# A change to a kernel

A Trainium2 kernel in raw Bass. Each change is traced through the code before it is run; then its result is given, and at the end why.

## The inputs

From the reference program:

~~~python
D_MODEL = 1024
BATCH = 1
SEQ = 256
DEPTH = 2
GRID_W = 64
CTX_LEN = 256
EPS = 1e-6
POOL_WINDOWS = (2, 4, 8, 16)
POOL_GROUPS = 4
POOL_GROUP_DIM = D_MODEL // 16
POOL_WIDTH = POOL_GROUPS * POOL_GROUP_DIM
SGU_CHUNK = 128
SGU_HEADS = 4
SGU_HEAD_DIM = D_MODEL // 16
SGU_WIDTH = SGU_HEADS * SGU_HEAD_DIM
NA_HEAD_DIM = 64
NA_HEADS = D_MODEL // 128
NA_WIDTH = NA_HEADS * NA_HEAD_DIM
NA_KH = 8
NA_KW = 16
ROPE_THETA = 10000.0
N_BRANCH = 3
D_FF = 4 * D_MODEL
P_END = POOL_WIDTH
U_END = P_END + SGU_WIDTH
VS_END = U_END + SGU_WIDTH
Q_END = VS_END + NA_WIDTH
K_END = Q_END + NA_WIDTH
V_END = K_END + NA_WIDTH
PROJ_COLS = V_END + N_BRANCH * D_MODEL
SPLIT_POINTS = (P_END, U_END, VS_END, Q_END, K_END, V_END)
N_MIXERS = 3
D_FF_2 = 4 * D_MODEL
NORM_EPS = 1e-6
ROPE_BASE = 10000.0
A_HEADS = 8
A_DQK = D_MODEL // (2 * A_HEADS)
A_DV = D_MODEL // A_HEADS
A_CHUNK = 128
A_IN = 2 * A_HEADS * A_DQK + A_HEADS * A_DV + D_MODEL + 4 * A_HEADS
SWA_HEADS = 16
def setup_inputs(seed=0):
    out = dict(first_inputs(seed))
    for name, value in second_inputs(seed + 1).items():
        if name != "x":
            out[name + "_2"] = value
    return out
def setup_inputs(seed=0):
    import zlib
    import numpy as np
    out = dict(_drawn_inputs(seed))
    spreads = {}
    factors = {'na_rpb': 7.042,
     'norm_mix_2': 6.592,
     'norm_ffn_2': 4.599,
     'mlstm_head_norm_2': 8.0,
     'swa_sink_2': 8.0,
     'final_norm_2': 2.797}
    for name, (base, spread) in spreads.items():
        noise = np.random.default_rng([zlib.crc32(name.encode()), seed]).standard_normal(out[name].shape)
        drawn = base * np.exp(spread * noise) if base else spread * noise
        out[name] = jnp.asarray(drawn.astype(out[name].dtype))
    for name, factor in factors.items():
        out[name] = (out[name] * factor).astype(out[name].dtype)
    return out
~~~

## The kernel

This version passes the check below. Parts that the changes do not touch are left out, as marked.

~~~python
from contextlib import ExitStack
import numpy as np
import concourse.bass as bass
from concourse import mybir
F32 = mybir.dt.float32
F32R = mybir.dt.float32r
ALU = mybir.AluOpType
ACT = mybir.ActivationFunctionType
AX_X = mybir.AxisListType.X
P = 128
D = 1024
KC = D // P
# ... lines 13 to 19 left out
HD = 64
# ... lines 21 to 43 left out
def make_plan():
# ... lines 45 to 56 left out
            n["u"] += 1
    def phase(kind, tiles=(), units=0, mods=(), per=1, twice=(), at=None, splits=0, extra=None, banks=(0, 1, 2, 3), halves=(), spread=False, **kw):
        ph = dict(kind=kind, norm=n["norm"], head=n["head"], x=n["x"], s=n["s"], u=n["u"], mu=n["mu"], **kw)
        mods = list(mods)
        steps, rest = [], None
        for i, e in enumerate(tiles):
            st = dict(i=i, s=n["s"] if e is not None else None, u=n["u"], units=e or 0, mods=[], modu=None, modkey=None, parts=[], late=False,
                      half=i in halves, extra=(extra or {}).get(i, ()))
            n["s"] += e is not None
            add_units((e or 0) + len(st["extra"]), banks)
            if at is None or i in at:
                count = 2 if i in twice else per
                st["mods"], mods = mods[:count], mods[count:]
            st["parts"] = [(key, range(2 if spread else 4)) for key in st["mods"]]
            if rest is not None:
                st["parts"].append((rest, range(2, 4)))
            rest = st["mods"][-1] if spread and st["mods"] else None
            full = [key for key, ks in st["parts"] if key[2] and ks[-1] == 3]
            assert len(full) < 2 or kind == "mod0"
            if full:
                st["modu"], st["modkey"] = n["mu"], full[0]
                n["mu"] += 1
            steps.append(st)
        assert not mods and rest is None
        add_units(units, banks)
        n["x"] += splits
        ph.update(steps=steps, end=n["u"])
        if kind == "to_h":
            hunits[:] = [st["u"] + c for st in steps for c in range(st["units"])]
        if kind == "norm":
            ph["hunits"] = list(hunits)
            ph["squares"] = {0: "first", 4: "joined"}.get(n["norm"], "layer")
            ph["sq"], ph["sq7"], ph["nrm"] = n["sq"], n["sq7"], n["nrm"]
            n["nrm"] += KC * ph["passes"]
            n["sq"] += ph["squares"] != "first"
            n["sq7"] += ph["squares"] != "first"
        phases.append(ph)
        return ph
    def blocks(layer, first, last):
        return [(layer, b, half) for b in range(first, last) for half in range(2)]
    small = {4: (("pool", 0), ("pool", 1)), 5: (("wp", 0), ("wp", 1), ("rope", 0), ("rope", 1)),
             6: (("rope", 2), ("rope", 3), ("sgu", 0), ("sgu", 1)), 7: (("rope", 4), ("rope", 5)),
             8: (("rope", 6), ("rope", 7))}
    phase("mod0", tiles=(None,) * 4, mods=blocks(0, 1, 2) + blocks(0, 0, 1) + blocks(0, 2, 4), per=2,
          layer=0, cols=ALL)
    for layer in range(4):
        block, l = layer // 2, layer % 2
        cols = ALL if l == 0 else LAT
        nt = cols // P
        base = dict(layer=layer, block=block, l=l, cols=cols)
        phase("aux", **base)
        passes = 2 if l == 1 else 1
        phase("norm", final=False, which=0, width=ALL, passes=passes, splits=KC * passes, **base)
# ... lines 110 to 125 stand in the diff
            phase("to_h", tiles=(2,) * 4, src="m", gate=2, name="m_out", **base)
        else:
            turns = lambda *cs: tuple(("rope", c) for c in cs)
            phase("s_in", tiles=(2, 2, 2, 4, 2), extra={2: turns(0, 1), 3: turns(8, 9), 4: turns(2, 3)}, **base)
            phase("s_heads", tiles=(2,), extra={0: turns(4, 5, 6, 7)}, banks=(0,), **base)
            n["head"] += 8
            k = n["turn"] % 4
            phase("to_h", tiles=(2,) * 4, src="attn", gate=2, name="s_out",
                  banks=tuple((2, 3, 0, 1)[(j - k) % 4] for j in range(4)), **base)
        phase("norm", final=False, which=1, width=cols, passes=1, splits=KC, **base)
        n["norm"] += 1
        spread = layer == 1
        in_ff1, at1, in_ff2, at2 = {
            0: (blocks(0, 10, 12) + blocks(1, 0, 8), range(16), blocks(1, 8, 12) + blocks(2, 2, 5) + blocks(2, 0, 2), range(16)),
            1: (blocks(2, 5, 7) + [(2, 7, 0)], range(1, 15, 3), [(2, 7, 1)] + blocks(2, 8, 9), range(0, 9, 4)),
            2: (blocks(2, 10, 12) + blocks(3, 0, 6), range(16), blocks(3, 6, 12), range(12)),
            3: ((), (), (), ())}[layer]
        phase("ff1", tiles=(2,) * 16, mods=in_ff1, at=at1, twice=(3, 7, 11, 15) if layer == 0 else (), spread=spread, **base)
        phase("to_h", tiles=((0,) * 7 + (4,)) * 2, splits=16, mods=in_ff2, at=at2, twice=(2, 6) if layer == 0 else (), spread=spread, src="ff", gate=5, name="ff2", **base)
        if layer == 0:
            phases[-1]["steps"][-1]["late"] = True
        if layer == 3:
            phase("norm", final=True, which=2, width=LAT, passes=1, **base)
            n["norm"] += 1
    return phases, bank_of, nth
def build(nc, io):
    plan, bank_of, nth = make_plan()
    ctx = ExitStack()
    with ctx:
        def sb(name, shape, dtype=F32):
            return ctx.enter_context(nc.sbuf_tensor(name, shape, dtype))
        def sem(name):
            return ctx.enter_context(nc.semaphore(name))
        ring = sb("ring", [P, SLOTS, TILE])
        w_h = sb("w_h", [P, 2, TILE], F32R)
        w_l = sb("w_l", [P, 2, TILE], F32R)
        h = sb("h", [P, KC, ALL])
        with nc.sbuf_tensor("hid", [P, 32, 512], F32) as hid:
            pass
        m_h = sb("m_h", [P, KC, 512], F32R)
        m_l = sb("m_l", [P, KC, 512], F32R)
        big = sb("big", [P, 16, 512])
        a_h = sb("a_h", [P, KC, 512], F32R)
        a_l = sb("a_l", [P, KC, 512], F32R)
        bias = sb("bias", [P, 2, 512])
        windows = sb("windows", [P, MH, RPB_WIN])
        with nc.sbuf_tensor("x0_h", [P, 4, 512], F32R) as x0_h, nc.sbuf_tensor("x0_l", [P, 4, 512], F32R) as x0_l:
            pass
        mask_r = x0_l[:, 3, :].rearrange("p (q n) -> p q n", q=2)
        ident_r = x0_l[:, 2, LAT:LAT + P]
        work = sb("work", [P, 6, 1024])
        scr = work[:, 1:3, :].rearrange("p b (q n) -> p b q n", q=2)
        pt = work[:, 0:4:3, :].rearrange("p b (q k n) -> p b q k n", q=2, k=4)
# ... lines 179 to 215 left out
        win = hid[:, 4:8, :].rearrange("p a n -> p (a n)").rearrange("p (k g n) -> p k g n", k=2, g=4)
# ... lines 217 to 221 left out
        loge = hid[:, 0:8, :]
        hs = hid[:, 8:16, :]
# ... lines 224 to 255 left out
        s_xh = sem("input_rounded")
        s_xl = sem("input_split")
# ... lines 258 to 350 left out
        for ph in plan:
# ... lines 352 to 365 left out
            elif kind == "post":
# ... lines 367 to 407 left out
        tiles, split_raw, mod_raw = [], {}, {}
# ... lines 409 to 413 left out
        def push_mods(mods):
            for key in mods:
# ... lines 416 to 433 left out
        for ph in plan:
            for st in ph["steps"]:
                if ph["kind"] != "mod0":
                    push_mods(st["mods"])
# ... lines 438 to 447 left out
        for ph in plan:
# ... lines 449 to 472 left out
        for ph in plan:
# ... lines 474 to 519 left out
        def hidden_pair(g):
            if g == 0:
                return x0_h[:, :, :], x0_l[:, :, :]
            return tuple(x[:, 4 * (g % 2):4 * (g % 2) + 4, :] for x in (a_h, a_l))
        def hidden_free(ph, g):
            return release[ph["steps"][max(g - 2, 0)]["s"] - (1 if g < 3 else 0)]
# ... lines 526 to 535 left out
        for ph in plan:
# ... lines 537 to 540 left out
        before = None
        for ph in plan:
            for st in ph["steps"]:
                for key in st["mods"]:
# ... lines 545 to 558 left out
        def _(sp):
# ... lines 560 to 570 left out
            def load_cond(ph):
                if ph["name"] == "m_out":
                    sp.wait_ge(s_mpt, 4 * MH)
                else:
                    sp.wait_ge(s_xl, ph["x"])
# ... lines 576 to 617 left out
            for ph in plan:
                kind = ph["kind"]
                if kind == "load_ctx":
                    sp.wait_ge(s_xl, ph["x"])
# ... lines 622 to 624 left out
                for st in ph["steps"]:
                    for key in st["mods"]:
# ... lines 627 to 644 left out
        def _(pe):
# ... lines 646 to 660 left out
            def fm(st, u, w, c, src, n, ks=range(KC), wait_input=None):
                out = bank(u)[:, 0:n]
                for k in ks:
                    if k == KC // 2:
                        second_half(st)
                    if wait_input is not None:
                        pe.wait_ge(s_xl, wait_input + k + 1)
# ... lines 668 to 687 left out
            def first_tiles(need, *tiles):
                ws = [tile(st) for st, _ in tiles]
                outs = [[bank(st["u"] + j)[:, 0:form.get("n", 256)] for j in range(st["units"])] for st, form in tiles]
                def chunk(i, k):
                    st, form = tiles[i]
                    kw = dict(skip_group_check=True)
                    pe.wait_ge(s_xh, need + k + 1)
# ... lines 695 to 700 left out
                    pe.wait_ge(s_xl, need + k + 1)
# ... lines 702 to 717 left out
            def row_products(st):
                for key in st["mods"]:
# ... lines 720 to 725 left out
            def turn_rows(st):
                b = st["mods"][-1][1]
# ... lines 728 to 802 left out
            for ph in plan:
# ... lines 804 to 838 left out
                elif kind == "b1_in":
# ... lines 840 to 845 left out
                    for i, st in list(enumerate(steps))[1 + ph["l"]:]:
                        w, u = tile(st), st["u"]
                        if i == 5:
                            pe.wait_ge(s_xl, ph["x"])
# ... lines 850 to 869 left out
                elif kind in ("mix", "post"):
# ... lines 871 to 962 left out
                elif kind == "to_h" and ph["src"] != "ff":
                    for i, st in enumerate(ph["steps"]):
# ... lines 965 to 967 left out
                        if ph["src"] == "m" and i == 0:
                            for ks in (range(0, 3), range(3, 8)):
                                if ks[0]:
                                    mean_square(MH - 1)
                                for k in ks:
                                    if k == KC // 2:
                                        second_half(st)
                                    pe.wait_ge(s_xl, ph["x"] - KC + k + 1)
# ... lines 976 to 987 left out
                elif kind == "to_h":
                    for i in range(2):
                        u = ph["steps"][8 * i + 7]["u"]
                        for kb in range(8):
# ... lines 992 to 994 left out
                            pe.wait_ge(s_xl, ph["x"] + g + 1)
                            for c in range(4):
                                out = (bank(u + c) if kb == 0 else PS[:, bank_of[u + c], :])[:, 0:cols]
                                for k in range(4):
                                    if k == 2:
                                        second_half(st)
                                    mm = product(out, [view4(x)[:, k, P * c:P * c + P] for x in w],
                                                 [x[:, k, 0:cols] for x in hidden_pair(g)], kb == 0 and k == 0,
# ... lines 1003 to 1036 left out
                elif kind == "m_heads":
# ... lines 1038 to 1040 left out
                    def qk(b):
# ... lines 1042 to 1045 left out
                        base = HD * (hh % 2)
                        nc.tensor.matmul(PS[:, 3 + b % 2, 0:ALL - c0],
                                         mq[base:base + HD, hh // 2, P * qt:P * qt + P],
                                         mk[base:base + HD, hh // 2, c0:ALL], start=True, stop=True).then_inc(s_qk, 1)
# ... lines 1050 to 1120 left out
                elif kind == "s_heads":
                    x0, p0 = ph["head"], ph["head"]
                    def pair_scores(v):
                        ch, qt = v // 2, v % 2
                        pe.wait_ge(s_rot, ch + 3)
                        if v >= 2:
                            pe.wait_ge(s_exp, x0 + v - 1)
# ... lines 1128 to 1136 left out
                    def pair_turn(v):
                        pe.wait_ge(s_probd, v + 1)
                        if v:
                            pe.wait_ge(s_pta, x0 + v)
# ... lines 1141 to 1145 left out
                    def pair_values(p):
                        pe.wait_ge(s_pta, x0 + 2 * p + 2)
# ... lines 1148 to 1181 left out
                    for v in range(16):
# ... lines 1183 to 1188 left out
                        if v == 15:
                            pe.wait_ge(s_exp, x0 + 16)
# ... lines 1191 to 1196 left out
        def _(act):
# ... lines 1198 to 1230 left out
            def round_hidden(ph, g):
# ... lines 1232 to 1235 left out
                if g:
                    act.wait_ge(*hidden_free(ph, g))
                nc.scalar.activation(hidden_pair(g)[0][:, :, 0:cols],
                                     hid[:, 4 * (g % 8):4 * (g % 8) + 4, 0:cols], ACT.Copy).then_inc(s_xh, 1)
            def rounded_norm(ph, j):
# ... lines 1241 to 1245 left out
                ins.then_inc(s_xh, 1)
# ... lines 1247 to 1254 left out
            for ph in plan:
# ... lines 1256 to 1327 left out
                elif kind == "ff1":
                    for i, st, u in steps_of(ph):
                        for c in range(2):
                            copy_unit(u + c, hid[:, 2 * i + c, 0:cols], slice(0, cols), ACT.Relu)
                        if i == 12:
                            round_hidden(ph, 0)
                elif kind == "to_h" and ph["src"] == "ff":
# ... lines 1335 to 1397 left out
                elif kind == "post":
                    def round_y(c):
# ... lines 1400 to 1403 left out
                        nc.scalar.activation((m_h if c < 4 else a_h)[:, c, 0:cols], yT[:, c, 0:cols], ACT.Copy,
                                             scale=0.5).then_inc(s_xh, 1)
# ... lines 1406 to 1443 left out
                elif kind == "m_heads":
# ... lines 1445 to 1480 left out
                    def round_out(hh):
                        act.wait_ge(s_hn, hh + 1)
                        nc.scalar.activation(m_h[:, hh, :], hs[:, hh, :], ACT.Copy).then_inc(s_xh, 1)
# ... lines 1484 to 1528 left out
                elif kind == "s_heads":
                    x0, p0 = ph["head"], ph["head"]
                    def pair_exps(v):
                        act.wait_ge(s_nm, x0 + v + 1)
                        if v >= 3:
                            act.wait_ge(s_tr, x0 + v - 2)
# ... lines 1535 to 1538 left out
                    def pair_turned(v):
                        p, qt = v // 2, v % 2
                        act.wait_ge(s_tr, x0 + v + 1)
# ... lines 1542 to 1561 left out
        def _(dve):
# ... lines 1563 to 1573 left out
            def split_w(n):
# ... lines 1575 to 1577 left out
                for i, c in enumerate(split_cols(n)):
# ... lines 1579 to 1581 left out
                    V.tensor_tensor(w_l[:, n % 2, c], ring[:, slot_of[split_raw[n]], c],
                                    w_h[:, n % 2, c].bitcast(F32), ALU.subtract).then_inc(s_wl, 1)
            def split_half(n, i):
# ... lines 1585 to 1587 left out
                V.tensor_tensor(w_l[:, n % 2, c], ring[:, slot_of[split_raw[n]], c],
                                w_h[:, n % 2, c].bitcast(F32), ALU.subtract).then_inc(s_wl, 1)
# ... lines 1590 to 1633 left out
                        out = dots
                        if dotted[0]:
                            dve.wait_ge(s_dve, dotted[0])
                    ins = V.tensor_tensor_reduce(out, w[:, j, :], silu_now[:, v, :], 1.0, 0.0, ALU.mult, ALU.add,
                                                 mod[:, layer % 2, 4 * b + 2 * half + j, v:v + 1])
                    if i == 2 * nv - 1:
                        ins.then_inc(s_mtile, 1)
                    elif v < nv - 1:
                        steps[0] += 1
                        dotted[0] = steps[0]
                        ins.then_inc(s_dve, 1)
            def mod_columns(st):
                if st["modu"] is None:
                    return
                layer, b, _ = st["modkey"]
                nv, mu = mod_vectors(st["modkey"]), st["modu"]
                if by_dots(st["modkey"]):
                    dve.wait_ge(s_mtile, mod_count[st["modkey"]])
                else:
                    dve.wait_ge(s_mcsum, summed[mu])
                m = mod[:, layer % 2, :, :]
                b0 = V_BMOD + 48 * layer + 4 * b
                sums = m[:, 4 * b:4 * b + 4, 0:nv]
                if st["modkey"] in by_pe:
                    src = PS[:, 2 + b // 2, 0:8].rearrange("p (c n) -> p c n", n=2)
                elif by_dots(st["modkey"]):
                    src = sums
                else:
                    for v in range(nv):
                        ins = V.tensor_reduce(sums[:, :, v], PS[:, 6 + v, :].rearrange("p (c n) -> p c n", n=P),
                                              AX_X, ALU.add)
                    step(ins)
                    src = sums
                ins = V.tensor_tensor(sums, src, vec[:, b0:b0 + 4].unsqueeze(2).broadcast_to([P, 4, nv]), ALU.add)
                if b in (3, 9):
                    which = 0 if b == 3 else 1
                    vg = (V_N1, V_N2)[which]
                    step(ins)
                    out = gain[:, layer % 2, which, :, 0:nv]
                    step(V.tensor_scalar(out, m[:, 24 * which + 8:24 * which + 16, 0:nv], 1.0, None, ALU.add))
                    ins = V.tensor_tensor(out, out, vec[:, vg + KC * layer:vg + KC * layer + KC]
                                          .unsqueeze(2).broadcast_to([P, KC, nv]), ALU.mult)
                ins.then_inc(s_mcol, 1)
            def steps_of(ph):
                for i, st in enumerate(ph["steps"]):
                    if split_before_mods(ph, st):
                        split_w(st["s"] + 1)
                    for key, ks in st["parts"] if not st["late"] else ():
                        last = [None, None] if ks[0] == 0 else last
                        mod_tile(key, st, last, ks)
                    split_w(st["s"] + 1)
                    yield i, st, st["u"]
                    if not st["late"]:
                        mod_columns(st)
# ... lines 1688 to 1693 stand in the diff
                cs = aux[:, A_ROPE:A_ROPE + 512].rearrange("p (s n) -> p s n", s=2)
                cos, sin = tiles_of(cs[:, 0, :]), tiles_of(cs[:, 1, :])
                if ph["block"] == 0 and c < 4:
                    cos, sin = cos[:, :, ::-1], sin[:, :, ::-1]
                x, tmp = tiles_of(rope_chunk(ph, c)), pt[:, 1, 0, 0:2, :]
                dve.wait_ge(s_unit, u + 1)
                V.tensor_tensor(tmp, tiles_of(PS[:, bank_of[u], 0:LAT]), sin, ALU.mult)
                step(V.tensor_tensor(x, x, cos, ALU.mult))
                V.tensor_tensor(x, x, tmp, ALU.add).then_inc(s_free[bank_of[u]], 1)
                wait_unit(dve, u)
            def sine_part(u, r):
                dve.wait_ge(s_unit, u + 1)
                if r >= 2:
                    dve.wait_ge(s_rot, r - 1)
                V.tensor_tensor(turned[:, r % 2, :], PS[:, bank_of[u], 0:LAT], aux[:, A_ROPE + LAT:A_ROPE + 2 * LAT],
                                ALU.mult).then_inc(s_free[bank_of[u]], 1)
            def weighted_square(c):
                x = h[:, c, 0:LAT]
                if c == KC - 1:
                    out, done = nrm[:, 0, 0:LAT], s_sq7
                else:
                    out, done = (weighted[c % 3] if c else ssum[:, 0:LAT]), s_wsq
                    if c >= 4:
                        dve.wait_ge(s_wadd, c - 3)
                V.scalar_tensor_tensor(out=out, in0=x, scalar=final_w[:, c:c + 1], in1=x, op0=ALU.mult, op1=ALU.mult
                                       ).then_inc(done, 1)
            def scaled(ph, j):
                k, parts = norm_item(ph, j)
                if j >= 2:
                    dve.wait_ge(s_xl, ph["x"] + j - 1)
                for s, c in parts:
                    ins = V.scalar_tensor_tensor(out=nrm[:, j % 2, c], in0=h[:, k, c],
                                                 scalar=gain[:, ph["layer"] % 2, ph["which"], k, s:s + 1],
                                                 in1=rs[:, c], op0=ALU.mult, op1=ALU.mult)
                ins.then_inc(s_nrm, 1)
            def rest_norm(ph, j):
                k, parts = norm_item(ph, j)
                dve.wait_ge(s_xh, ph["x"] + j + 1)
                for s, c in parts:
                    ins = V.scalar_tensor_tensor(
                        out=a_l[:, k, c], in0=nrm[:, j % 2, c],
                        scalar=mod[:, ph["layer"] % 2, 24 * ph["which"] + k, s:s + 1],
                        in1=a_h[:, k, c].bitcast(F32), op0=ALU.add, op1=ALU.subtract)
                ins.then_inc(s_xl, 1)
            def context_norm(ph, chunks):
                for j in chunks[::2]:
                    scaled(ph, KC + j)
                    scaled(ph, KC + j + 1)
                    rest_norm(ph, KC + j)
                    rest_norm(ph, KC + j + 1)
            def normed_gate_input(ph):
                nt = ph["cols"] // P
                for tt in range(nt):
                    wait_unit(dve, ph["steps"][2]["u"] + tt)
# ... lines 1748 to 1752 left out
                step(V.tensor_tensor(x, x, total.unsqueeze(2).broadcast_to([P, nt, 256]), ALU.subtract))
# ... lines 1754 to 1758 left out
            def small_unit(ph, u, what, c):
# ... lines 1760 to 1763 left out
                elif what == "wp":
                    dve.wait_ge(s_unit, u + 1)
                    v = V_PS + 2 * ph["l"] + c
                    src, hi = PS[:, bank_of[u], 0:cols], m_h[:, c, 0:cols]
                    step(V.tensor_scalar(hi, src, vec[:, v:v + 1], None, ALU.mult))
                    V.scalar_tensor_tensor(out=m_l[:, c, 0:cols], in0=src, scalar=vec[:, v:v + 1],
                                           in1=hi.bitcast(F32), op0=ALU.mult, op1=ALU.subtract
                                           ).then_inc(s_free[bank_of[u]], 1)
                else:
                    dve.wait_ge(s_unit, u + 1)
                    x, hi = uT[:, c, 0:cols], m_h[:, 2 + c, 0:cols]
                    step(V.tensor_tensor(x, PS[:, bank_of[u], 0:cols], x, ALU.mult))
                    step(V.tensor_copy(hi, x))
                    V.tensor_tensor(m_l[:, 2 + c, 0:cols], x, hi.bitcast(F32), ALU.subtract
# ... lines 1778 to 1784 left out
            for ph in plan:
                kind, u = ph["kind"], ph["u"]
                cols = ph.get("cols")
                if kind == "mod0":
                    b1, b0, b2, b3 = ph["steps"]
                    for key in b1["mods"]:
                        mod_tile(key, b1, [None, None])
                    mod_tile(b3["mods"][0], b3, [None, None])
                    mod_columns(b1)
                    mod_tile(b3["mods"][1], b3, [None, None])
# ... lines 1795 to 1846 left out
                elif kind == "mix":
# ... lines 1848 to 1879 left out
                    def out(i):
# ... lines 1881 to 1884 left out
                        hi, lo = m_h[:, 4 + pair, qs], m_l[:, 4 + pair, qs]
                        step(V.tensor_copy(hi, src))
                        V.tensor_tensor(lo, src, hi.bitcast(F32), ALU.subtract).then_inc(s_o, 1)
# ... lines 1888 to 1902 left out
                    for i in range(n):
                        g, r = divmod(i, per)
                        if i >= 1:
                            out(i - 1)
                        probs_t(i)
                        if i + 1 < n:
                            rowmax(i + 1)
                        if per == 4 and r == 0:
                            split_w(s0 + 3 * g + 1)
                        if r == per - 3 or (per == 2 and r == 0):
                            split_w(s0 + 3 * g + 2)
                        if i + 1 < n:
                            inverse(i + 1)
                        if r == per - 2:
                            branches(g, 0)
                            split_w(s0 + 3 * g + 3)
                            branches(g, 1)
                        if per == 2 and r == 1:
                            split_w(s0 + 3 * g + 4)
                    split_w(s0 + 13)
                    out(n - 1)
                elif kind == "post":
                    def rest_y(c):
                        dve.wait_ge(s_xh, ph["x"] + c + 1)
                        hi, lo = ((m_h, m_l) if c < 4 else (a_h, a_l))
                        V.scalar_tensor_tensor(out=lo[:, c, 0:cols], in0=yT[:, c, 0:cols], scalar=0.5,
                                               in1=hi[:, c, 0:cols].bitcast(F32), op0=ALU.mult, op1=ALU.subtract
                                               ).then_inc(s_xl, 1)
                    def gate_unit(c):
                        return ph["steps"][c // 2 - 1]["u"] + c % 2 if c >= 2 else ph["u"] - 2 + c
                    for i, st, u in steps_of(ph):
                        if i == 4:
                            rest_y(0)
                            rest_y(1)
                        for j in range(4 if i >= 3 else 0):
                            c = 4 * (i - 3) + j
                            wait_unit(dve, gate_unit(c))
                            dve.wait_ge(s_unit, u + j + 1)
                            gt, y = gate_a[:, c, 0:cols], yT[:, c, 0:cols]
                            V.scalar_tensor_tensor(out=gt, in0=gt, scalar=1.0, in1=PS[:, bank_of[u + j], 0:cols],
                                                   op0=ALU.add, op1=ALU.mult).then_inc(s_free[bank_of[u + j]], 1)
                            if c >= 4:
                                wait_unit(dve, u + j)
                                dve.wait_ge(s_ys, KC * ph["l"] + c + 1)
                                V.tensor_tensor(y, y, gt, ALU.add).then_inc(s_y47, 1)
                                rest_y(c - 2)
                    rest_y(6)
                    rest_y(7)
                elif kind == "to_h":
                    dve.wait_ge(s_mcol, mod_unit_of[ph["layer"], 2 * ph["gate"] + 1] + 1)
                    if ph["src"] == "m":
                        dve.wait_ge(s_hfin, KC)
                    if ph["src"] == "ff" and ph["layer"] == 1:
                        fin = vec[:, V_FIN:V_FIN + KC]
# ... lines 1957 to 1962 stand in the diff
                            for s, cc in segs(cols):
                                ins = V.scalar_tensor_tensor(
                                    out=h[:, c, cc], in0=PS[:, bank_of[u + j], cc],
                                    scalar=mod[:, ph["layer"] % 2, 8 * ph["gate"] + c, s:s + 1],
                                    in1=h[:, c, cc], op0=ALU.mult, op1=ALU.add)
                            ins.then_inc(s_free[bank_of[u + j]], 1)
                            if ph["src"] == "ff" and ph["layer"] == 1:
                                wait_unit(dve, u + j)
                                weighted_square(c)
                            elif c == KC - 1:
                                wait_unit(dve, u + j)
                                V.tensor_tensor(nrm[:, 0, 0:cols], h[:, c, 0:cols], h[:, c, 0:cols], ALU.mult
                                                ).then_inc(s_sq7, 1)
                            if st["late"]:
                                key = st["parts"][-1][0]
                                last = [None, None] if j == 0 else last
                                mod_tile(key, st, last, range(j, j + 1))
                elif kind == "ff1":
                    for _ in steps_of(ph):
                        pass
                elif kind == "m_in":
                    def scan_rows(d):
                        wait_unit(dve, ph["u"])
                        li, lf, B = G[:, 2 * d, :], G[:, 2 * d + 1, :], Bc[:, d, :]
                        dve.wait_ge(s_ga, d + 1)
                        step(V.tensor_scalar(lf, lf, 0.0, None, ALU.min))
                        step(V.tensor_tensor(lf, lf, B, ALU.subtract))
                        if d == 0:
                            parts = (slice(LAT, ALL), slice(0, LAT))
                            last = (slice(ALL - 1, ALL), None)
                        else:
                            parts = (slice(ALL - 1, LAT - 1, -1), slice(LAT - 1, None, -1))
                            last = (slice(LAT, LAT + 1), None)
                        ini = 0.0
                        for pr, la in zip(parts, last):
                            step(V.tensor_tensor_scan(B[:, pr], one_row[:, pr], lf[:, pr], ini, ALU.mult, ALU.add))
                            ini = None if la is None else B[:, la]
                        step(V.tensor_tensor(li, li, B, ALU.subtract))
                        M = lf
                        ini = 0.0
                        for pr, la in zip(parts, last):
                            step(V.tensor_tensor_scan(M[:, pr], li[:, pr], li[:, pr], ini, ALU.max, ALU.max))
                            ini = None if la is None else M[:, la]
                        ins = V.tensor_tensor(B, B, M, ALU.add)
                        if d == 1:
                            ins.then_inc(s_gd, 1)
                        else:
                            step(ins)
                    def gate_columns():
                        dve.wait_ge(s_cols, 1)
                        src = PS[:, 5, :].rearrange("p (w t g n) -> p w t g n", w=2, t=4, g=2, n=32)
                        for what in range(2):
                            for d in range(2):
# ... lines 2016 to 2027 left out
                elif kind == "m_heads":
# ... lines 2029 to 2043 left out
                    for b in range(n):
# ... lines 2045 to 2048 left out
                        x0, x1 = mbuf(b)[:, 0, 0:nk], mbuf(b)[:, 1, 0:nk]
                        dve.wait_ge(s_qk, b + 1)
                        for d, x in enumerate((x0, x1)):
# ... lines 2052 to 2065 left out
                        V.scalar_tensor_tensor(out=x0, in0=x1, scalar=rc[:, 1:2], in1=x0, op0=ALU.mult, op1=ALU.add
# ... lines 2067 to 2100 left out
                elif kind == "s_heads":
                    x0, p0 = ph["head"], ph["head"]
                    def pair_max(v):
                        m = nmax[:, v % 4, :]
                        dve.wait_ge(s_sc, x0 + v + 1)
# ... lines 2106 to 2109 left out
                    def pair_inverse(v):
                        r = rsum[:, v % 4, :]
                        dve.wait_ge(s_exp, x0 + v + 1)
# ... lines 2113 to 2119 left out
                    def pair_out(p):
                        dve.wait_ge(s_pv, p0 + p + 1)
                        src, hi = PS[:, 1, 0:LAT], m_h[:, p, 0:LAT]
                        step(V.tensor_copy(hi, src))
                        V.tensor_tensor(m_l[:, p, 0:LAT], src, hi.bitcast(F32), ALU.subtract).then_inc(s_o, 1)
# ... lines 2125 to 2139 left out
                        if v in (8, 10):
                            split_half(ph["s"] + 2, v // 2 - 4)
                    pair_out(7)
        @block.gpsimd
        def _(pool):
            pool.wait_ge(s_const, CONST)
            pool.wait_ge(s_ctxld, 32)
            steps = [0]
            squared = []
            def square(ph, k):
                if ph["squares"] == "joined":
                    if 0 < k < KC - 1:
                        pool.wait_ge(s_wsq, k + 1)
                        if k > 1:
                            pool.wait_ge(s_wadd, k - 1)
                        x = ssum[:, 0:LAT]
                        nc.gpsimd.tensor_tensor(x, x, weighted[k % 3], ALU.add
                                                ).then_inc(s_wadd if k < KC - 2 else s_sq, 1)
                elif ph["squares"] == "layer" and k < KC - 1:
                    wait_unit(pool, ph["hunits"][k])
                    add_square(k, slice(0, ph["width"]), s_sq if k == KC - 2 else None)
            def final_latents(ph):
                lat = [h[:, k, 0:LAT] for k in range(KC)]
                def step(ins):
                    steps[0] += 1
                    ins.then_inc(s_pool, 1)
                    pool.wait_ge(s_pool, steps[0])
                pool.wait_ge(s_xl, ph["x"])
                step(nc.gpsimd.tensor_tensor(fin_sum, lat[0], lat[0], ALU.mult))
                for k in range(1, KC):
                    step(nc.gpsimd.tensor_tensor(fin_sq[k % 2], lat[k], lat[k], ALU.mult))
                    ins = nc.gpsimd.tensor_tensor(fin_sum, fin_sum, fin_sq[k % 2], ALU.add)
                    if k < KC - 1:
                        step(ins)
                    else:
                        ins.then_inc(s_fsum, 1)
                pool.wait_ge(s_frs, 1)
                for x in lat:
                    ins = nc.gpsimd.tensor_tensor(x, x, fin_rs, ALU.mult)
                step(ins)
                for k, x in enumerate(lat):
                    nc.gpsimd.tensor_scalar(x, x, vec[:, V_FIN + k:V_FIN + k + 1], None, ALU.mult).then_inc(s_hfin, 1)
            def add_square(k, c, last=None):
                x = h[:, k, c]
                if k == 0:
                    steps[0] += 1
                    nc.gpsimd.tensor_tensor(ssum[:, c], x, x, ALU.mult).then_inc(s_pool, 1)
                    return
                steps[0] += 1
                nc.gpsimd.tensor_tensor(sqb[:, k % 2, c], x, x, ALU.mult).then_inc(s_pool, 1)
                pool.wait_ge(s_pool, steps[0])
                ins = nc.gpsimd.tensor_tensor(ssum[:, c], ssum[:, c], sqb[:, k % 2, c], ALU.add)
                if last is None:
                    steps[0] += 1
# ... lines 2194 to 2208 stand in the diff
                if kind == "norm":
                    for k in range(KC):
                        if k not in squared:
                            square(ph, k)
                    squared.clear()
                elif kind == "ff1":
                    for i in range(32):
                        wait_unit(pool, ph["steps"][i // 2]["u"] + i % 2)
# ... lines 2217 to 2226 stand in the diff
                                pool.wait_ge(*release[ph["steps"][0]["s"]])
                            add_square(g - 1, slice(LAT, ALL), s_sqctx if g == KC else None)
                        if 10 <= g < 14:
                            square(plan[plan.index(ph) + (1 if ph["layer"] == 3 else 2)], g - 10)
                            squared.append(g - 10)
                elif kind == "mix":
                    n = len(ph["heads"])
                    lat0, per = n - 8, n // 4
                    def mask_bias(i):
                        pair, qt = (i - lat0) // 2, (i - lat0) % 2
                        if i >= lat0 + 2:
                            pool.wait_ge(s_nm, ph["head"] + i - 1)
                        c = slice(LAT * qt, LAT * qt + LAT)
                        for a in range(2):
                            window = windows[:, 2 * pair + a, :]
                            shifted = bass.AP(window.tensor, window.offset + 2 * RPB_W * (1 - qt),
                                              [list(window.ap[0]), [RPB_W, 4], [1, GRID]])
                            ins = nc.gpsimd.tensor_tensor(
                                bias[:, a, c].rearrange("p (i c) -> p i c", i=4), shifted,
                                aux[:, A_MASK + LAT * qt:A_MASK + LAT * qt + LAT].rearrange("p (i c) -> p i c", i=4), ALU.add)
                        ins.then_inc(s_bias, 1)
                    def add_sgu(c):
                        wait_unit(pool, ph["steps"][3 * (c // 2) + 2]["u"] + 2 * (c % 2) + 1)
                        y = yT[:, c, 0:cols]
                        nc.gpsimd.tensor_tensor(y, y, gate[:, 2 + c % 2, 0:cols], ALU.add).then_inc(s_ys, 1)
                    pool.wait_ge(s_mcol, ph["mu"])
                    pool.wait_ge(s_aux, AUX_LANDED[ph["layer"]])
                    pool.wait_ge(s_winld, 32 * (ph["l"] + 1))
                    mask_bias(lat0)
                    mask_bias(lat0 + 1)
                    for i in range(-1, n):
                        if lat0 + 2 <= i + 3 < n:
                            mask_bias(i + 3)
                        if i >= 0 and i % per == per - 2:
                            add_sgu(2 * (i // per))
                            add_sgu(2 * (i // per) + 1)
                elif kind == "post":
                    for c in range(4):
                        wait_unit(pool, ph["steps"][3]["u"] + c)
                        pool.wait_ge(s_ys, KC * ph["l"] + c + 1)
                        y = yT[:, c, 0:cols]
                        nc.gpsimd.tensor_tensor(y, y, gate_a[:, c, 0:cols], ALU.add).then_inc(s_y03, 1)
                elif kind == "m_in":
                    final_latents(ph)
                elif kind in ("s_in", "s_heads"):
                    pool.wait_ge(s_aux, AUX_LANDED[3])
                    for st in ph["steps"]:
                        for e, (_, c) in enumerate(st["extra"]):
                            r, x = rotation(c), rope_chunk(ph, c)
                            wait_unit(pool, st["u"] + st["units"] + e)
                            steps[0] += 1
                            nc.gpsimd.tensor_tensor(x, x, aux[:, A_ROPE:A_ROPE + LAT], ALU.mult).then_inc(s_pool, 1)
                            pool.wait_ge(s_pool, steps[0])
# ... lines 2280 to 2309 left out
def shape_constants():
# ... lines 2311 to 2314 left out
    for base in (0, HD):
        for j in range(HD // 2):
            lo, hi = base + 2 * j, base + 2 * j + 1
            rot[hi, 0, lo] = -1.0
            rot[lo, 0, hi] = 1.0
            lo, hi = base + j, base + j + HD // 2
            rot[hi, 1, lo] = -1.0
            rot[lo, 1, hi] = 1.0
# ... lines 2323 to 2341 left out
    for g, w in enumerate((2, 4, 8, 16)):
        lo, hi = np.clip(t - w // 2, 0, LAT), np.clip(t + w - w // 2, 0, LAT)
        inside = (t[:, None] >= lo[None, :]) & (t[:, None] < hi[None, :])
        win[g] = np.where(inside, 1.0 / (hi - lo)[None, :].astype(np.float32), 0.0) - np.eye(LAT)
# ... lines 2346 to 2395 left out
~~~

## The check

Each version is built for the chip and then run in the instruction-level simulator with its race detector on. The run must end, and the outputs must be finite and agree with the reference within bounds. A version can fail by a data race, a semaphore race, a deadlock, NaN or inf, wrong values, a read of memory that it has not written, or a refusal by the build. The simulator fills memory that was never written with NaN and refuses most reads of bytes that still belong to an earlier tile.

## Change 1, to the kernel above

~~~diff
--- before.py
+++ after.py
@@ -110,16 +110,16 @@
         n["norm"] += 1
         if block == 0:
             phase("b1_in", tiles=(nt, 2, nt, 2, 2, 2, 2, 4, 4), extra=small,
-                  mods=blocks(0, 4, 6) if l == 0 else (), at=(1, 2, 7, 8), **base)
+                  mods=blocks(0, 4, 8) if l == 0 else (), at=range(1, 9), **base)
             if layer == 1:
                 phase("load_ctx", block=1)
             heads = ([("ctx", h) for h in range(8)] if l == 0 else []) + [("lat", h) for h in range(8)]
             phase("mix", tiles=(2, 2, 4) * 4 + (2,), halves=(2, 5, 8, 11), banks=(0, 1, 2), heads=heads, **base)
             n["head"] += len(heads)
-            phase("post", tiles=(2, 2, 2, 4, 4), splits=KC, mods=blocks(0, 6, 8) + [(0, 8, 0)] if l == 0 else (),
+            phase("post", tiles=(2, 2, 2, 4, 4), splits=KC, mods=blocks(0, 8, 9) if l == 0 else (),
                   heads=heads, **base)
             phase("to_h", tiles=(2,) * 4, src="y", gate=2, name="w_o",
-                  mods=[(0, 8, 1)] + blocks(0, 9, 10) if l == 0 else (), **base)
+                  mods=blocks(0, 9, 10) if l == 0 else (), **base)
         elif l == 0:
             phase("m_in", tiles=(1,) + (2,) * 4 + (4,), halves=(0,), mods=blocks(2, 9, 10), at=(3, 4), **base)
             phase("m_heads", tiles=(2, 4, 2, 4, 2, 4, 2), banks=(0, 1, 2), splits=KC, **base)
@@ -1688,6 +1688,13 @@
             def rest_x(n, lo, x, hi):
                 dve.wait_ge(s_xh, n + 1)
                 V.tensor_tensor(lo, x, hi.bitcast(F32), ALU.subtract).then_inc(s_xl, 1)
+            def rest_hidden(ph, g):
+                cols = ph["cols"]
+                dve.wait_ge(s_xh, ph["x"] + g + 1)
+                dve.wait_ge(*hidden_free(ph, g))
+                hi, lo = (x[:, :, 0:cols] for x in hidden_pair(g))
+                V.tensor_tensor(lo, hid[:, 4 * (g % 8):4 * (g % 8) + 4, 0:cols], hi.bitcast(F32), ALU.subtract
+                                ).then_inc(s_xl, 1)
             def rotate(ph, u, c):
                 def tiles_of(y):
                     return y.rearrange("p (q n) -> p q n", n=P)
@@ -1957,6 +1964,8 @@
                         step(V.tensor_tensor(final_w[:, :], fin, fin, ALU.mult))
                         step(V.tensor_scalar(final_w[:, :], final_w[:, :], EPS, None, ALU.add))
                     for i, st, u in steps_of(ph):
+                        if ph["src"] == "ff" and i + 1 < 16:
+                            rest_hidden(ph, i + 1)
                         for j in range(st["units"]):
                             c = (2 * i + j) if ph["src"] != "ff" else 4 * (i // 8) + j
                             dve.wait_ge(s_unit, u + j + 1)
@@ -2194,15 +2203,11 @@
                     ins.then_inc(s_pool, 1)
                 else:
                     ins.then_inc(last, 1)
-            def rest_hidden(ph, g):
-                x0 = ph["x"]
+            def first_rest_hidden(ph):
                 cols = ph["cols"]
-                pool.wait_ge(s_xh, x0 + g + 1)
-                if g:
-                    pool.wait_ge(*hidden_free(ph, g))
-                hi, lo = (x[:, :, 0:cols] for x in hidden_pair(g))
-                nc.gpsimd.tensor_tensor(lo, hid[:, 4 * (g % 8):4 * (g % 8) + 4, 0:cols],
-                                        hi.bitcast(F32), ALU.subtract).then_inc(s_xl, 1)
+                pool.wait_ge(s_xh, ph["x"] + 1)
+                hi, lo = (x[:, :, 0:cols] for x in hidden_pair(0))
+                nc.gpsimd.tensor_tensor(lo, hid[:, 0:4, 0:cols], hi.bitcast(F32), ALU.subtract).then_inc(s_xl, 1)
             for ph in plan:
                 kind, u = ph["kind"], ph["u"]
                 cols = ph.get("cols")
@@ -2217,10 +2222,9 @@
                         x = hid[:, i, 0:cols]
                         nc.gpsimd.tensor_tensor(x, x, x, ALU.mult).then_inc(s_ff, 1)
                         if i == 27:
-                            rest_hidden(ph, 0)
+                            first_rest_hidden(ph)
                 elif kind == "to_h" and ph["src"] == "ff":
                     for g in range(1, 16):
-                        rest_hidden(ph, g)
                         if ph["layer"] == 1 and g < 9:
                             if g == 1:
                                 pool.wait_ge(s_ctxld, 48)
~~~

### Trace

1. The diff, hunk by hunk.
 - Plan: for layer 0, `b1_in` takes `blocks(0, 4, 8)` at steps 1 to 8. `post` takes `blocks(0, 8, 9)` and the `w_o` phase takes `blocks(0, 9, 10)`. This touches the mod tiles, `mu` counts, ring order and `s_mcol`.
 - DVE gains `rest_hidden(ph, g)`, which reads `hid` and `hi`, writes `lo` and increments `s_xl`.
 - DVE calls `rest_hidden(ph, i + 1)` in each ff2 step with `i + 1 < 16`.
 - Pool's helper becomes `first_rest_hidden`, for g = 0 only, on the `x0_h`/`x0_l` pair.
 - Pool calls it at `i == 27` of ff1, and the call for g = 1..15 is removed.

2. Key count. The old plan gave `b1_in` 4 keys, `post` 4 + 1 = 5, and `w_o` 1 + 2 = 3, for a total of 12. The new plan gives 8, 2 and 2, also 12. `range(1, 9)` is eight steps with `per=1`, so `assert not mods and rest is None` holds. The order stays (4,0), (4,1), ... (9,1). For l = 1 the tuple is empty and nothing is taken.

3. Full keys. With `spread` false each part has `range(4)`, so a key is full when `key[2]` is 1. In `b1_in` these fall on steps 2, 4, 6 and 8; in `post` and `w_o` on step 1. There is one per step, so `len(full) < 2` holds. The `to_h` consumer waits for `mod_unit_of[layer, 2*gate+1]`, block 5 for gate 2. That block is now finished at step 4 of `b1_in`, well before `w_o`. Blocks 6 to 9 feed the second norm, and block 9 is still finished in step 1 of `w_o`.

4. Does any step of `b1_in` lack service for a mod key? DVE's `steps_of` is generic, but the `b1_in` body on DVE and part of the one on PE are left out. PE walks `list(enumerate(steps))[1 + ph["l"]:]`, which includes steps 1 to 8 for l = 0. Nothing printed limits the keys to steps 1, 2, 7 and 8. Pool in `mix` waits on `s_mcol >= ph["mu"]`, and that value follows the plan. No fault is shown here.

5. Buffers of the moved subtraction. `hidden_pair(1)` is `a_h[:, 4:8]`, `hidden_pair(2)` is `a_h[:, 0:4]`, and g = 3 reuses the halves of g = 1. For g = 3, `hidden_free` gives `release[steps[1]["s"]]`, the tile in which PE read g = 1. For g = 15 it gives step 13, which read g = 13. For g = 1 and 2 it is `steps[0]["s"] - 1`, the last ff1 tile. `hi` is covered by `s_xh >= x + g + 1`. The data are ordered for every g.

6. Operand legality. `lo` and `hi` are F32R, `hi` is bitcast to F32, and `hid` is F32, all in SBUF and starting at partition 0. The same operation form stands in `split_w` on DVE. It fits VectorE.

7. Can DVE hang? At step i it waits for ACT's round of g = i + 1, which needs PE to have released step i - 1. It also waits for `hidden_free(i + 1)`, again step i - 1. PE's step i - 1 needs the rest for g = i - 1, issued by DVE at step i - 2, so nothing circles. First trip, i = 0: the wait is on the last ff1 tile, whose weight split DVE has already issued. Middle trip, i = 7: `rest_hidden(8)` stands before the four PSUM units of step 7 and needs only step 6. Last trip, i = 15: no call. In layer 0 the late mod tile follows the units as before. No cycle appears.

8. Pool after the removal. The waits that left are `s_xh` and `hidden_free`, for each g. For layer 1 the context squares keep `pool.wait_ge(*release[ph["steps"][0]["s"]])` at g = 1. Squares at g = 10..13 of a "layer" norm use `wait_unit(pool, ph["hunits"][k])`, and those of the "joined" norm use `s_wsq`. `hunits[0]` is a unit of step 7, so PE is past step 0 and its read of the x0 pair by then. The accesses to `h` carry their own waits.

9. Semaphore `s_xl`. In the old code every increment of an ff2 run, x + 1 to x + 16, came from Pool in its own order. Now Pool gives one (g = 0) and DVE gives fifteen. PE waits `pe.wait_ge(s_xl, ph["x"] + g + 1)`. For g = 0 that is x + 1, a threshold with no record of who raised it. Is DVE's first increment ordered behind Pool's?

10. DVE's path for g = 1. Its conditions are `s_xh >= x + 2`, the release of the last ff1 tile, and the split and mod work of step 0. `s_xh` reaches x + 2 through ACT's `round_hidden(ph, 1)`, which follows `round_hidden(ph, 0)` and waits for the same release. The PE release needs only the ff1 products and banks. ACT drains those banks through `copy_unit(..., ACT.Relu)` and does not need Pool's subtraction. In the printed text neither branch waits for `first_rest_hidden`.

11. Pool's path for g = 0. It runs after `nc.gpsimd.tensor_tensor(x, x, x, ALU.mult).then_inc(s_ff, 1)` at i = 27. Pool reaches this only after 28 squares, each waiting for an ff1 unit. PE and ACT can finish all sixteen ff1 tiles with Pool still behind. ACT's rounding of g = 1 reads `hid[:, 4:8]`, which needs the squares up to index 7. Four lines of `round_hidden` are left out, so a stronger wait on `s_ff` is not excluded. But even `s_ff` at base + 28 covers only square 27, and the subtraction follows it. Only a count above 28 would bring Pool's later squares into the chain.

12. Would such a later count order the subtraction's completion? The Trainium skill's GPSIMD reference says each core starts instruction N+1 when its own share of N is done, with completion gated by all eight cores. A count of 29 or more would put the subtraction earlier in each core's work. The data read by g = 1 call for no such count, and the printed lines show none.

13. Consequence. If DVE's increment comes first, `s_xl` stands at x + 1 with `x0_l` unwritten or partly written, and PE's wait for g = 0 passes. PE then multiplies by stale `x0_l`. Even where timing puts Pool first, two engines raise one semaphore unordered and either increment can meet the wait. Elsewhere the kernel keeps such pairs apart, for instance `s_y03` for Pool and `s_y47` for DVE, or `s_sq` and `s_sq7`.

14. Did the old code ever change `s_xl` hands unordered? The norm's DVE increments are consumed by PE before the ff1 units are done, and Pool's g = 0 follows ff1 units, so that handover is ordered. At the end PE waits for x + 16 before the `h` units that lead to the next norm. The overlap is new, and first arises at layer 0's ff1 to ff2 boundary.

15. Forecast. The plan counts, buffer reuse and wait graph close. The one open fault is `s_xl` at x + 1, which Pool's g = 0 or DVE's g = 1 can satisfy. It rests on the omitted lines of `round_hidden` carrying only the count that the data require. A semaphore race is the expected first report, with a data race on `x0_l` as its companion.

Verdict before the run: it fails with a semaphore race (chance of passing: 34 in 100).

### Result

The version failed with a semaphore race.

~~~text
SemaphoreRace: DVE (I-18684) increments semaphore 116:input_split from 25 to 26 and is not ordered after PE (I-3974)'s wait for it >= 25, which can be met by Pool (I-22114) (incremented it to 25) and also by this update: on hardware the wait may pass after either.
~~~

## Trying a fix

Step 13 found this fault: PE's wait for 25 is ph["x"] + 1 in layer 0, Pool's 25 is g = 0, and DVE's 26 is g = 1. DVE's first increment must follow Pool's, which a DVE wait for that count supplies.

~~~diff
--- before.py
+++ after.py
@@ -1693,4 +1693,6 @@
                 dve.wait_ge(s_xh, ph["x"] + g + 1)
                 dve.wait_ge(*hidden_free(ph, g))
+                if g == 1:
+                    dve.wait_ge(s_xl, ph["x"] + 1)
                 hi, lo = (x[:, :, 0:cols] for x in hidden_pair(g))
                 V.tensor_tensor(lo, hid[:, 4 * (g % 8):4 * (g % 8) + 4, 0:cols], hi.bitcast(F32), ALU.subtract
~~~

DVE's increments for g = 1 to 15 now all follow Pool's for g = 0, which is the one that PE's wait counts. Pool's subtraction needs ff1 units and ACT's first rounding, neither of which waits for ff2 work on DVE, so no cycle is visible. The same line covers all four layers. The remaining risk is a second fault in the moved mod tiles or in omitted b1_in lines, which the first report may have hidden. Chance of passing: 83 in 100.

The patched version passed the check.

The pass confirms that the wait orders DVE's g = 1 increment behind Pool's g = 0; the moved mod tiles pass too, though not tested alone, and the patched version was not run on a chip. It cures the fault. "DVE's first increment must follow Pool's" is too strong: following PE's wait, or a separate semaphore like `s_y03`, would also serve. DVE gives up overlapping g = 1 with Pool's subtraction.

## Why change 1 failed

An increment that a wait did not count is safe when it is ordered after the wait, or after the increments that the wait counted. The message reports that the new one has neither order. Before the change, Pool made all sixteen increments of a run in its own order.

A chip could be harmed too: if DVE came first, PE might multiply by a stale or half-written `x0_l`.

The trace in hindsight. The forecast before the first run was right. Steps 9 and 10 decided it and hold.

In step 7, the statement that at step i DVE "also waits for `hidden_free(i + 1)`, again step i - 1" does not hold at i = 1: g = 2 gives `steps[0]["s"] - 1`, the last ff1 tile and not step 0, as step 5 had it. ACT's `round_hidden` waits for the same `hidden_free`. The deadlock finding stands. In step 3 the word "still" misleads: the old plan finished block 9 in step 2 of `w_o`, and the new one finishes it in step 1. Nothing rests on that.

Steps 10 to 12 and 15 rested on the left-out lines of `round_hidden`; the message settles that no wait there supplies the order. The data race on `x0_l` named as companion was not reported separately. In the patched version the g = 0 wait can pass only after Pool's write.

To carry over. When part of a run of increments on one semaphore moves to another engine, check at the handover that the new engine's first increment is ordered after the old engine's last or after the wait that counts it, since a count does not record who raised it.
